# A change to a kernel

A Trainium2 kernel in Tile for eight cores. Each change is traced through the code before it is run; then its result is given, and at the end why.

## The inputs

From the reference program:

~~~python
D_MODEL = 1024
BATCH = 1
SEQ = 256
DEPTH = 2
N_MIXERS = 2
N_ATTN_LAYERS = (DEPTH + 1) // 2
N_RET_LAYERS = DEPTH // 2
NORM_EPS = 1e-6
N_NORMS = 6
D_FF = 2816
DILATED_GROUPS = ((128, 1), (512, 4), (2048, 16))
N_GROUPS = len(DILATED_GROUPS)
H_A = 16
DH_A = 64
D_A = H_A * DH_A
ATTN_IN_COLS = N_GROUPS * 3 * D_A
BLK = 64
NEG_INF = -1e30
NUM_BUCKETS = 32
REL_MAX_DISTANCE = 1024
H_R = 4
DK_R = D_MODEL // H_R
DV_R = 2 * D_MODEL // H_R
D_V = H_R * DV_R
RET_IN_COLS = 2 * H_R * DK_R + 3 * D_V
RET_CHUNK = 128
ROPE_BASE = 10000.0
kernel_name = "hybrid_dilated_attn_retention_macaron"
_drawn_inputs = setup_float32
def setup_float32(seed: int = 0) -> dict:
    key = jax.random.key(0)
    ks = jax.random.split(key, 12)
    f32 = jnp.float32
    x = jax.random.normal(ks[0], (BATCH, SEQ, D_MODEL), f32)
    norm_gains = 1.0 + 0.05 * jax.random.normal(ks[1], (DEPTH, N_NORMS, D_MODEL), f32)
    ffn_w_gate = jax.random.normal(ks[2], (DEPTH, 2, D_MODEL, D_FF), f32) * D_MODEL ** -0.5
    ffn_w_up = jax.random.normal(ks[3], (DEPTH, 2, D_MODEL, D_FF), f32) * D_MODEL ** -0.5
    ffn_w_down = jax.random.normal(ks[4], (DEPTH, 2, D_FF, D_MODEL), f32) * D_FF ** -0.5
    attn_w_in = jax.random.normal(ks[5], (N_ATTN_LAYERS, D_MODEL, ATTN_IN_COLS), f32) * D_MODEL ** -0.5
    attn_w_out = jax.random.normal(ks[6], (N_ATTN_LAYERS, D_A, D_MODEL), f32) * D_A ** -0.5
    rel_bias = 0.5 * jax.random.normal(ks[7], (N_GROUPS * H_A, NUM_BUCKETS), f32)
    ret_w_in = jax.random.normal(ks[8], (N_RET_LAYERS, D_MODEL, RET_IN_COLS), f32) * D_MODEL ** -0.5
    ret_w_out = jax.random.normal(ks[9], (N_RET_LAYERS, D_V, D_MODEL), f32) * D_V ** -0.5
    base = -(5.0 + jnp.arange(H_R, dtype=f32)) * math.log(2.0)
    ret_decay_logit = base[None, None, :] + 0.1 * jax.random.normal(ks[10], (N_RET_LAYERS, 2, H_R), f32)
    return {"x": x, "norm_gains": norm_gains, "ffn_w_gate": ffn_w_gate, "ffn_w_up": ffn_w_up,
            "ffn_w_down": ffn_w_down, "attn_w_in": attn_w_in, "attn_w_out": attn_w_out,
            "rel_bias": rel_bias, "ret_w_in": ret_w_in, "ret_w_out": ret_w_out,
            "ret_decay_logit": ret_decay_logit}
def setup_float32(seed=0):
    import zlib
    import numpy as np
    out = dict(_drawn_inputs(seed))
    spreads = {}
    factors = {}
    for name, (base, spread) in spreads.items():
        noise = np.random.default_rng([zlib.crc32(name.encode()), seed]).standard_normal(out[name].shape)
        drawn = base * np.exp(spread * noise) if base else spread * noise
        out[name] = __import__('jax').numpy.asarray(drawn.astype(out[name].dtype))
    for name, factor in factors.items():
        out[name] = (out[name] * factor).astype(out[name].dtype)
    return out
def setup_inputs():
    return {k: jnp.asarray(v).astype(jnp.bfloat16) for k, v in setup_float32(0).items()}
~~~

## The kernel

This version passes the check below.

~~~python
import math
import numpy as np
import concourse.bass as bass
import concourse.tile as tile
from concourse import mybir
G8 = [list(range(8))]
BF = mybir.dt.bfloat16
F32 = mybir.dt.float32
I32 = mybir.dt.int32
A = mybir.AluOpType
AF = mybir.ActivationFunctionType
AX = mybir.AxisListType
EPS = 1e-6
MAGIC = 1597463007.0
_C = (1.87625699, -1.25139632, 0.375139998)
CR = _C[2]
K0, K1 = _C[0] / CR, _C[1] / CR
D = 1024
FF = 352
CH = ((0, 128), (128, 128), (256, 96))
def input_shard_spec():
    c8 = ("core_a", "core_b", "hbm")
    return {
        "ffn_w_gate": (None, None, None, c8),
        "ffn_w_up": (None, None, None, c8),
        "ffn_w_down": (None, None, c8, None),
        "attn_w_out": (None, c8, None),
        "ret_w_out": (None, ("core_a", "core_b"), None),
        "ret_decay_logit": (None, None, ("core_a", "core_b")),
    }
def _bf16(a):
    import ml_dtypes
    return np.ascontiguousarray(np.asarray(a, dtype=np.float32).astype(ml_dtypes.bfloat16))
def _buckets(rel):
    half, max_exact = 16, 8
    n = np.abs(rel)
    large = max_exact + (np.log(np.maximum(n, 1) / max_exact) / np.log(1024 / max_exact) * (half - max_exact)).astype(
        np.int64
    )
    large = np.minimum(large, half - 1)
    return (rel > 0) * half + np.where(n < max_exact, n, large)
def _bias_table():
    variants = [(0, -1), (0, 0), (0, 1), (1, 0), (2, 0)]
    out = np.zeros((33, 5, 256), np.float32)
    dil = (1, 4, 16)
    for v, (g, sh) in enumerate(variants):
        for m in range(256):
            delta = 2 * (m - 127) + sh
            ok = delta % dil[g] == 0 and abs(delta) <= 64 * dil[g] and m < 255
            if ok:
                out[int(_buckets(np.array([delta]))[0]), v, m] = 1.0
            else:
                out[32, v, m] = -1e30
    return out
def _rope_tables():
    inv = 1.0 / (10000.0 ** np.linspace(0.0, 1.0, 128))
    inv = inv.astype(np.float32)
    out = np.zeros((2, 128, 2, 128), np.float32)
    for t in range(2):
        pos = (2 * np.arange(128) + t).astype(np.float32)
        ang = (inv[:, None] * pos[None, :]).astype(np.float32)
        out[t, :, 0] = np.cos(ang.astype(np.float64))
        out[t, :, 1] = np.sin(ang.astype(np.float64))
    return out
def _decay_tables():
    out = np.zeros((2, 128, 4, 2, 128), np.float32)
    j = np.arange(128)[:, None]
    i = np.arange(128)[None, :]
    for t in range(2):
        for s in range(2):
            diff = 2 * (i - j) + t - s
            out[t, :, 0, s] = np.maximum(diff, 0)
            out[t, :, 1, s] = (diff >= 0) / 16.0
            out[t, :, 2, s] = np.maximum(-diff, 0)
            out[t, :, 3, s] = (diff <= 0) / 16.0
    return out
def kernel(tc: tile.TileContext, ins: dict, outs: list) -> None:
    nc = tc.nc
    consts = dict(
        bias=nc.inline_tensor(_bf16(_bias_table().reshape(33, 1280)), name="bias_onehot"),
        rope=nc.inline_tensor(np.ascontiguousarray(_rope_tables().reshape(256, 256)), name="rope_tab"),
        decay=nc.inline_tensor(_bf16(_decay_tables().reshape(256, 1024)), name="decay_tab"),
        ident=nc.inline_tensor(
            _bf16(np.concatenate([np.eye(128), np.eye(128)[::-1]], axis=1)), name="ident_tab"
        ),
    )
    with (
        tc.sbuf_pool(name="wts", bufs=1) as wp,
        tc.sbuf_pool(name="wk", bufs=2) as wk,
        tc.psum_pool(name="ps", bufs=1) as ps,
        tc.tile_pool(name="dr", bufs=1, space=bass.MemoryType.DRAM) as dr,
        tc.manual_schedule(
            engines={mybir.EngineType.PE, mybir.EngineType.DVE, mybir.EngineType.Activation}
        ),
    ):
        _body(tc, ins, outs, consts, wp, wk, ps, dr)
def _body(tc, ins, outs, consts, wp, wk, ps, dr):
    nc = tc.nc
    PE, V, S, Gp, SY = nc.tensor, nc.vector, nc.scalar, nc.gpsimd, nc.sync
    pid = SY.partition_id()
    own_t = SY.snap(pid % 2)
    head = SY.snap(pid // 2)
    flight = []
    def ld(out, in_, depth=3):
        d = SY.dma_start(out=out, in_=in_)
        if len(flight) >= depth:
            tc.add_manual_dep(
                d.ins,
                flight[-depth],
                mybir.DependencyInfo(mybir.DependencyClass.Sync, mybir.DependencyReason.DATA),
                reason="loads in flight",
            )
        flight.append(d.ins.name)
    xin = wp.tile([128, 2, D], BF, name="xin")
    xsrc = ins["x"][0].rearrange("(i t) d -> i t d", t=2)
    ld(xin[:, 0], xsrc[:, 0], 9)
    idt = wp.tile([128, 256], BF, name="idt")
    ld(idt[:], consts["ident"][:, :], 9)
    ident, flip = idt[:, 0:128], idt[:, 128:256]
    dl = wp.tile([1, 2], BF, name="dl")
    ld(dl[:], ins["ret_decay_logit"][0].rearrange("a b -> b a"), 9)
    ld(xin[:, 1], xsrc[:, 1], 9)
    graw = wp.tile([128, 12, 8], BF, name="graw")
    gsrc = ins["norm_gains"].rearrange("l n (p k) -> p (l n) k", k=8)
    with nc.allow_non_contiguous_dma(reason="small gain table"):
        ld(graw[:, 0:1], gsrc[:, 0:1], 9)
    wg, wu, wd = {}, {}, {}
    queue = []
    def ldq(out, in_):
        queue.append((out, in_))
    def pump(n, after=None):
        for _ in range(min(n, len(queue))):
            out, in_ = queue.pop(0)
            d = SY.dma_start(out=out, in_=in_)
            if after is not None:
                tc.add_manual_dep(
                    d.ins,
                    after.ins.name,
                    mybir.DependencyInfo(mybir.DependencyClass.Sync, mybir.DependencyReason.DATA),
                    reason="loads follow an exchange",
                )
    def load_ffn(l, f, ld, extra=None):
        slot = l * 2 + f if l * f == 0 else 0
        g_ = wp.tile([128, 8, FF], BF, name=f"wg{l}{f}", tag=f"wg{slot}")
        u_ = wp.tile([128, 8, FF], BF, name=f"wu{l}{f}", tag=f"wu{slot}")
        d_ = wp.tile([128, 3, D], BF, name=f"wd{l}{f}", tag=f"wd{slot}")
        for dst, src in ((g_, ins["ffn_w_gate"]), (u_, ins["ffn_w_up"])):
            sv = src[l, f].rearrange("(p k) f -> p k f", k=8)
            for k in range(0, 8, 4):
                ld(dst[:, k : k + 4], sv[:, k : k + 4])
        if extra is not None:
            extra()
        ds_ = ins["ffn_w_down"][l, f]
        for c, (c0, n) in enumerate(CH):
            ld(d_[:n, c], ds_[c0 : c0 + n])
        wg[l, f], wu[l, f], wd[l, f] = g_, u_, d_
    xown = wp.tile([32, D], BF, name="xown")
    oh = wp.tile([33, 1280], BF, name="oh")
    rb = wp.tile([33, 3, 2], BF, name="rb")
    V.memset(rb[32:33], 1.0)
    def load_small():
        ld(xown[:], ins["x"][0, bass.ds(pid * 32, 32), :], 9)
        ld(oh[:], consts["bias"][:, :], 9)
        with nc.allow_non_contiguous_dma(reason="small tables"):
            for g in range(3):
                ld(rb[0:32, g], ins["rel_bias"][bass.ds(pid * 2 + 16 * g, 2), :].rearrange("r b -> b r"), 9)
            ld(graw[:, 1:12], gsrc[:, 1:12], 9)
    load_ffn(0, 0, lambda o, i: ld(o, i, 9), load_small)
    wqkv = wp.tile([128, 9, 8, 128], BF, name="wqkv")
    qsrc = ins["attn_w_in"][0].rearrange("(p k) (c f) -> p c k f", k=8, f=1024)
    for n, c in enumerate((1, 0, 4, 3, 7, 6, 2, 5, 8)):
        (ldq if n >= 4 else ld)(wqkv[:, c], qsrc[:, c, :, bass.ds(pid * 128, 128)])
    wao = wp.tile([128, D], BF, name="wao")
    bias = wp.tile([128, 2, 6, 128], BF, name="bias")
    scr = dr.tile([10, 256], BF, name="scr")
    tbs = wp.tile([2, 5, 256], BF, name="tbs")
    def load_bias():
        SY.dma_start(out=scr[:].rearrange("(h v) m -> h v m", h=2), in_=tbs[:])
        for h in range(2):
            SY.dma_start(
                out=bias[:, h, 0:5],
                in_=bass.AP(scr[:].tensor, scr[:].offset + h * 1280, [[1, 128], [256, 5], [1, 128]]),
            )
    def queue_rest():
        ldq(wao[:], ins["attn_w_out"][0])
        load_ffn(0, 1, ldq)
        ldq(dtab[:], consts["decay"][bass.ds(own_t * 128, 128), :].rearrange("p (c s n) -> p c s n", c=4, s=2))
        load_ffn(1, 0, ldq)
        ldq(rtab[:], consts["rope"][:, :].rearrange("(t p) (c n) -> p t c n", t=2, c=2))
        ldq(rtq[:], consts["rope"][bass.ds(own_t * 128, 128), :].rearrange("p (c n) -> p c n", c=2))
        rsrc = ins["ret_w_in"][0].rearrange("(p k) f -> p k f", k=8)
        for t_, base, n in ((wrk, 1024, 256), (wrv, 2048, 512), (wrq, 0, 256), (wrf, 4096, 512), (wrb, 6144, 512)):
            step = 1024 // n
            for k in range(0, 8, step):
                ldq(t_[:, k : k + step], rsrc[:, k : k + step, bass.ds(head * n + base, n)])
        for c in range(4):
            ldq(wro[:, c], ins["ret_w_out"][0, c * 128 : c * 128 + 128])
        load_ffn(1, 1, ldq)
    rtab = wp.tile([128, 2, 2, 128], F32, name="rtab")
    rtq = wp.tile([128, 2, 128], F32, name="rtq")
    dtab = wp.tile([128, 4, 2, 128], BF, name="dtab")
    wrq = wp.tile([128, 8, 256], BF, name="wrq")
    wrk = wp.tile([128, 8, 256], BF, name="wrk")
    wrr = wp.tile([128, 3, 8, 512], BF, name="wrr")
    wrv, wrf, wrb = (wrr[:, i] for i in range(3))
    wro = wp.tile([128, 4, D], BF, name="wro")
    ones = wp.tile([128, 128], BF, name="ones")
    V.memset(ones[:], 1.0 / D)
    one = wp.tile([128, 128], BF, name="one")
    V.memset(one[:], 1.0)
    onesf = wp.tile([128, 128], F32, name="onesf")
    V.memset(onesf[:], 1.0)
    onef = onesf[0:1, 0:1]
    epsr = wp.tile([1, 128], F32, name="epsr")
    V.memset(epsr[:], EPS)
    onerow = onesf[0:1, 0:16]
    def warm(n):
        pw = ps.tile([128, 4, 128], F32, name="pw", tag="gu", bufs=3)
        for i in range(n):
            PE.matmul(
                pw[:], ones[:], ones[:].unsqueeze(1).to_broadcast([128, 4, 128]), start=(i == 0), stop=(i == n - 1)
            )
    def table(func, after):
        d = S.preload_act_table(func)
        if after is not None:
            tc.add_manual_dep(
                d.ins,
                after.ins.name,
                mybir.DependencyInfo(mybir.DependencyClass.NoSync, mybir.DependencyReason.DATA),
                reason="table order",
            )
    def newton(m, n, fill=()):
        fill = list(fill)
        def tmp(nm):
            return wk.tile([128, n], F32, name=nm, tag=f"{nm}_{n}")
        def gap():
            if fill:
                fill.pop(0)()
        y, a, z, p1, r = (tmp(x) for x in ("nw_y", "nw_a", "nw_z", "nw_p", "nw_r"))
        V.tensor_scalar(
            out=y[:].bitcast(I32), in0=m.bitcast(I32), scalar1=-0.5, scalar2=MAGIC, op0=A.mult, op1=A.add
        )
        V.tensor_tensor(out=a[:], in0=y[:], in1=y[:], op=A.mult)
        V.tensor_tensor(out=z[:], in0=a[:], in1=m, op=A.mult)
        gap()
        V.scalar_tensor_tensor(out=p1[:], in0=z[:], scalar=K1, in1=z[:], op0=A.add, op1=A.mult)
        gap()
        V.scalar_tensor_tensor(out=r[:], in0=p1[:], scalar=K0, in1=y[:], op0=A.add, op1=A.mult)
        while fill:
            gap()
        return r
    table(AF.Exp, None)
    warm(5)
    pdl = ps.tile([128, 2], F32, name="pdl", tag="st", bufs=2)
    PE.matmul(pdl[:], one[0:1, :], dl[:], start=True, stop=True)
    edl = wp.tile([128, 2], F32, name="edl")
    d = S.activation(out=edl[:], in_=pdl[:], func=AF.Exp)
    table(AF.Ln, d)
    lg = wp.tile([128, 2], F32, name="lg")
    d = S.activation(out=lg[:], in_=edl[:], func=AF.Ln, scale=-1.0, bias=1.0)
    gain = wp.tile([128, 12, 8], F32, name="gain")
    V.tensor_copy(gain[:, 0], graw[:, 0])
    def gb(l, n):
        return gain[:, l * 6 + n].unsqueeze(2)
    def gb2(l, n):
        return gain2[:, l * 6 + n].unsqueeze(2)
    def new_hm():
        return wk.tile([128, 2, 8, 128], BF, name="hm")
    def kj(hm, t, k):
        return hm[:, t].rearrange("p r (k j) -> p r k j", k=8)[:, :, k, :]
    def jk(hm, t, k):
        return hm[:, t].rearrange("p r (j k) -> p (r j) k", k=8)[:, :, k]
    hm0 = wk.tile([128, 8, 2, 128], BF, name="hm")
    for t in range(2):
        src = xin[:, t].rearrange("i (p k) -> i k p", k=8)
        for hf in range(2):
            tag, bufs = (("dn", 2), ("dn", 2), ("sm", 1), ("st", 2))[t * 2 + hf]
            pt = ps.tile([128, 4, 128], BF, name="pt", tag=tag, bufs=bufs)
            for k in range(4):
                PE.transpose(pt[:, k], src[:, hf * 4 + k], ident)
            if hf == 0:
                V.tensor_tensor(
                    out=hm0[:, 0:4, t], in0=pt[:], in1=gain[:, 0, 0:4].unsqueeze(2).to_broadcast([128, 4, 128]),
                    op=A.mult,
                )
            else:
                for k in range(4):
                    d = S.activation(
                        out=hm0[:, 4 + k, t], in_=pt[:, k], func=AF.Copy, scale=gain[:, 0, 4 + k : 5 + k]
                    )
        if t == 0:
            warm(2)
    ssq = wp.tile([128, 2], F32, name="ssq")
    xsq, xsq2 = (wrr[:, i, 0:2].rearrange("p a b -> p (a b)") for i in range(2))
    d = S.activation(out=xsq, in_=xin[:, 0], func=AF.Square, accum_out=ssq[:, 0:1])
    table(AF.Silu, d)
    V.scalar_tensor_tensor(
        out=xsq2, in0=xin[:, 1], scalar=1.0, in1=xin[:, 1], op0=A.mult, op1=A.mult, accum_out=ssq[:, 1:2]
    )
    ms0 = wp.tile([128, 2], F32, name="ms0")
    V.tensor_scalar(out=ms0[:], in0=ssq[:], scalar1=1.0 / D, scalar2=EPS, op0=A.mult, op1=A.add)
    r0 = newton(ms0[:], 2)
    r0d = wk.tile([128, 2, 128], F32, name="r0d", tag="f256", bufs=5)
    for t in range(2):
        V.tensor_scalar(out=r0d[:, t], in0=ident, scalar1=r0[:, t : t + 1], scalar2=None, op0=A.mult)
    for i, f in ((1, 0.5 * CR), (2, 1.0), (3, CR), (4, 1.0), (5, 0.5 * CR), (6, 1.0), (7, 0.5 * CR), (8, 1.0),
                 (9, CR), (10, 1.0), (11, 0.5 * CR)):
        Gp.tensor_scalar(out=gain[:, i], in0=graw[:, i], scalar1=f, scalar2=None, op0=A.mult)
    gain2 = wp.tile([128, 11, 8], F32, name="gain2")
    Gp.tensor_tensor(out=gain2[:], in0=gain[:, 0:11], in1=gain[:, 1:12], op=A.mult)
    def exchange(dst, src, stream, **how):
        with tc.collective(replica_groups=G8, shared_outs=[dst], sems=1, stream=stream) as cc:
            (sem,) = cc.sems
            inc = cc.remote_dma_broadcast_einops(dst, src, remote_sem=sem, **how)
            cc.wait_inc(sem, inc, acquire=[dst])
    def a2a(part, t):
        recv = wk.tile([128, 8, 128], BF, name=f"recv{t}", bufs=1)
        exchange(recv[:], part[:].rearrange("p s k j -> p s (k j)"), f"s{t}", rearrange="R p S f -> S p R f")
        return recv
    def ag(dst, src, stream):
        exchange(dst, src, stream, repeat="R p f -> S p R f")
    def evict_part(pds, part):
        ev = []
        for q in range(2):
            o = part[:, :, q * 4 : q * 4 + 4, :].rearrange("p s k j -> p k s j")
            i = pds[q][:].rearrange("p k (s j) -> p k s j", s=8)
            ev.append(V.tensor_copy(o, i) if q == 0 else S.activation(out=o, in_=i, func=AF.Copy))
        return ev
    def new_pds():
        return [ps.tile([128, 4, 128], F32, name=f"pd{q}", tag="dn", bufs=2) for q in range(2)]
    xT = [None, None]
    def own_rows():
        pto = ps.tile([128, 8, 32], BF, name="pto", tag="st", bufs=2)
        osrc = xown[:].rearrange("r (p k) -> r k p", k=8)
        for k in range(8):
            PE.transpose(pto[:, k], osrc[:, k], ident[0:32, 0:32])
        for t in range(2):
            x_ = wk.tile([128, 8, 16], F32, name=f"xT{t}")
            V.tensor_copy(x_[:], pto[:].rearrange("p k (j t) -> p t k j", t=2)[:, t])
            xT[t] = x_
    B3 = [128, 8, 16]
    def mean_sq(src, t, eps):
        st = ps.tile([128, 16], F32, name="st", tag="st", bufs=2)
        PE.matmul(st[:], epsr[:], eps, start=True, stop=False)
        sq = wk.tile(B3, BF, name=f"sq{t}")
        S.activation(out=sq[:], in_=src, func=AF.Square)
        def mm():
            for k in range(8):
                PE.matmul(st[:], ones[:], sq[:, k], start=False, stop=(k == 7))
            return st
        return mm
    def residual_gain(t, pre):
        xg = wk.tile(B3, F32, name=f"xg{t}", bufs=1)
        Gp.tensor_tensor(out=xg[:], in0=xT[t][:], in1=gb(*pre).to_broadcast(B3), op=A.mult)
        return xg
    def chain(t, recv, slots, post, pre, m_prev, nxt, mixer=False, loads=0):
        hm, s, ms = nxt
        if pre is not None:
            xg = residual_gain(t, pre)
        sm = ps.tile(B3, F32, name="sm", tag="sm", bufs=1)
        for n, r in enumerate(slots):
            PE.matmul(
                sm[:], ident, recv[:, r].rearrange("p (k j) -> p k j", k=8),
                start=(n == 0), stop=(n == len(slots) - 1),
            )
        mm = mean_sq(sm[:], t, onerow if m_prev is None else m_prev[0:1, :])
        if pre is not None:
            hgg = wk.tile(B3, F32, name=f"hgg{t}", bufs=1)
            V.tensor_tensor(out=hgg[:], in0=sm[:], in1=gb2(*post).to_broadcast(B3), op=A.mult)
        hg = wk.tile(B3, F32, name=f"hg{t}", bufs=1)
        V.tensor_tensor(out=hg[:], in0=sm[:], in1=gb(*post).to_broadcast(B3), op=A.mult)
        fill = yield
        st = mm()
        rs = newton(st[:], 16, fill or ())
        rb_ = rs[:].unsqueeze(1).to_broadcast(B3)
        if pre is not None:
            hr2 = wk.tile(B3, F32, name=f"hr2{t}", bufs=1)
            V.tensor_tensor(out=hr2[:], in0=hgg[:], in1=rb_, op=A.mult)
            snd = wk.tile([128, 128], BF, name=f"snd{t}")
            so = snd[:].rearrange("p (j k) -> p k j", k=8) if mixer else snd[:].rearrange("p (k j) -> p k j", k=8)
            d = V.tensor_tensor(out=so, in0=hr2[:], in1=xg[:], op=A.add)
            ag(hm[:, t], snd[:], f"s{t}")
            pump(loads, d)
        yield
        hr = wk.tile(B3, F32, name=f"hr{t}", bufs=1)
        V.tensor_tensor(out=hr[:], in0=hg[:], in1=rb_, op=A.mult)
        x_ = wk.tile(B3, F32 if pre is not None else BF, name=f"xT{t}" if pre is not None else f"xo{t}")
        V.tensor_tensor(out=x_[:], in0=hr[:], in1=xT[t][:], op=A.add)
        xT[t] = x_
        if pre is not None:
            mm2 = mean_sq(x_[:], t, onerow)
        yield
        if pre is not None:
            st2 = mm2()
        fill = yield
        if pre is not None:
            r2 = newton(st2[:], 16, fill or ())
            ag(s[:, t], r2[:], f"q{t}")
            S.copy(ms[t][:], st2[0:1, :])
        yield
    def run(gen):
        for _ in gen:
            pass
    def out_rows(t):
        row = wk.tile([16, 128, 8], BF, name="row")
        for hf in range(2):
            pr = ps.tile([16, 4, 128], BF, name="pr", tag="gu", bufs=3)
            for k in range(4):
                PE.transpose(pr[:, k], xT[t][:, hf * 4 + k], ident)
            o = row[:, :, hf * 4 : hf * 4 + 4].rearrange("r p k -> r k p")
            if hf == 0:
                V.tensor_copy(o, pr[:])
            else:
                S.activation(out=o, in_=pr[:], func=AF.Copy)
        big = (wqkv, wrr)[t][0:16].rearrange("p a b c -> p (a b c)")[:, 0 : 8 * D]
        every = big.rearrange("p (r d) -> p r d", r=8)
        ag(every, row[:].rearrange("r p k -> r (p k)"), f"s{t}")
        SY.dma_start(out=outs[0][0].rearrange("(r j t) d -> t j r d", r=8, t=2)[t], in_=every)
    def new_stage():
        return (
            new_hm(),
            wk.tile([128, 2, 8, 16], F32, name="sall"),
            [wk.tile([1, 16], F32, name=f"ms{t}") for t in range(2)],
        )
    def gate_up(l, f, t, stage):
        hm, s, _ = stage
        h = wk.tile([128, 3, 128], BF, name=f"h{t}")
        sb = s[:, t].rearrange("p r j -> p (r j)")
        pgs, sls = {}, {}
        def mm(c, which):
            c0, n = CH[c]
            if which == 0:
                pgs[c] = ps.tile([128, 2, 128], F32, name="pg", tag="gu", bufs=3)
            w_ = (wg, wu)[which][l, f]
            for k in range(8):
                PE.matmul(pgs[c][:n, which], w_[:, k, c0 : c0 + n], kj(hm, t, k), start=(k == 0), stop=(k == 7))
        def gs(c):
            n = CH[c][1]
            gs_ = wk.tile([128, 128], F32, name="gs", tag="gs", bufs=3)
            V.tensor_tensor(out=gs_[:n], in0=pgs[c][:n, 0], in1=sb[:n], op=A.mult)
            sls[c] = wk.tile([128, 128], BF, name="sl", tag="sl", bufs=3)
            S.activation(out=sls[c][:n], in_=gs_[:n], func=AF.Silu, scale=CR)
        def hh(c):
            n = CH[c][1]
            V.tensor_tensor(out=h[:n, c], in0=pgs[c][:n, 1], in1=sls[c][:n], op=A.mult)
        return mm, gs, hh, h
    def down_mm(pds, l, f, h, c):
        c0, n = CH[c]
        wv = wd[l, f][:n, c].rearrange("q (p k) -> q k p", k=8)
        for kk in range(8):
            PE.matmul(
                pds[kk // 4][:, kk % 4], wv[:, kk], h[:n, c],
                start=(c == 0 and kk % 4 == 0), stop=(c == 2 and kk % 4 == 3),
            )
    def down_out(pds, t, loads):
        part = wk.tile([128, 8, 8, 16], BF, name=f"part{t}", bufs=1)
        ev = evict_part(pds, part)
        recv = a2a(part, t)
        pump(loads, ev[-1])
        return recv
    def down(l, f, t, h, loads=0):
        pds = new_pds()
        for c in range(3):
            down_mm(pds, l, f, h, c)
        return down_out(pds, t, loads)
    def half(l, f, t, stage, other, early, loads):
        mm, gs, hh, h = gate_up(l, f, t, stage)
        order = [(c, w_) for c in range(3) for w_ in range(2)]
        for u in order[:early]:
            mm(*u)
        next(other)
        for u in order[early : early + 1]:
            mm(*u)
        other.send([lambda: gs(0)])
        for u in order[early + 1 :]:
            mm(*u)
        gs(1)
        hh(0)
        next(other)
        gs(2)
        hh(1)
        pds = new_pds()
        down_mm(pds, l, f, h, 0)
        hh(2)
        down_mm(pds, l, f, h, 1)
        next(other)
        down_mm(pds, l, f, h, 2)
        next(other)
        return down_out(pds, t, loads)
    def ffn(l, f, stage, p1, post, pre, mixer=False, loads=0, out_rows=None):
        nxt = new_stage() if pre is not None else (None, None, None)
        rc0 = half(l, f, 0, stage, p1, 2, loads)
        n0 = chain(0, rc0, range(8), post, pre, stage[2][0], nxt, mixer, loads)
        rc1 = half(l, f, 1, stage, n0, 4, loads)
        if out_rows is not None:
            out_rows(0)
        n1 = chain(1, rc1, range(8), post, pre, stage[2][1], nxt, mixer, loads)
        return nxt, n1
    stage0 = new_stage()
    stage = new_stage()
    s0 = stage0[1][:].rearrange("p t r j -> p (t r j)")
    pgs = [ps.tile([128, 2, 256], F32, name="pg0", tag="gu", bufs=3) for _ in CH]
    for k in range(8):
        for c, (c0, n) in enumerate(CH):
            PE.matmul(
                pgs[c][:n, 0], wg[0, 0][:, k, c0 : c0 + n], hm0[:, k].rearrange("p t n -> p (t n)"),
                start=(k == 0), stop=(k == 7),
            )
    own_rows()
    prs = ps.tile([128, 256], F32, name="prs", tag="sm", bufs=1)
    PE.matmul(prs[:], onesf[:], r0d[:].rearrange("p t n -> p (t n)"), start=True, stop=True)
    V.tensor_copy(s0, prs[:])
    hh = wk.tile([128, 3, 2, 128], BF, name="hh", bufs=1)
    sl0 = []
    for g, v0, nv in ((0, 0, 2), (0, 2, 1), (1, 3, 1), (2, 4, 1)):
        pb = ps.tile([2, 512], F32, name="pb", tag="st", bufs=2)
        PE.matmul(pb[:, : nv * 256], rb[:, g], oh[:, v0 * 256 : (v0 + nv) * 256], start=True, stop=True)
        S.activation(
            out=tbs[:, v0 : v0 + nv], in_=pb[:, : nv * 256].rearrange("p (v m) -> p v m", v=nv), func=AF.Copy
        )
    pus = []
    for c, (c0, n) in enumerate(CH):
        gs = wk.tile([128, 256], F32, name="gs0", tag="f256", bufs=5)
        V.tensor_tensor(out=gs[:n], in0=pgs[c][:n, 0], in1=s0[:n], op=A.mult)
        sl = wk.tile([128, 256], BF, name="sl0", bufs=3)
        dsl = S.activation(out=sl[:n], in_=gs[:n], func=AF.Silu, scale=CR)
        sl0.append(sl)
    for c, (c0, n) in enumerate(CH):
        pu = ps.tile([128, 256], F32, name="pu", tag=("dn", "dn", "sm")[c], bufs=(2, 2, 1)[c])
        for k in range(8):
            PE.matmul(
                pu[:n], wu[0, 0][:, k, c0 : c0 + n], hm0[:, k].rearrange("p t n -> p (t n)"),
                start=(k == 0), stop=(k == 7),
            )
        V.tensor_tensor(out=hh[:n, c].rearrange("p t n -> p (t n)"), in0=pu[:n], in1=sl0[c][:n], op=A.mult)
    table(AF.Exp, dsl)
    mms = [mean_sq(xT[t][:], t, onerow) for t in range(2)]
    rc0 = down(0, 0, 0, hh[:, :, 0], 2)
    for t in range(2):
        st2 = mms[t]()
        S.copy(stage0[2][t][:], st2[0:1, :])
    n0 = chain(0, rc0, range(8), (0, 1), (0, 2), stage0[2][0], stage, True, 1)
    rc1 = down(0, 0, 1, hh[:, :, 1], 1)
    p1 = chain(1, rc1, range(8), (0, 1), (0, 2), stage0[2][1], stage, True, 1)
    queue_rest()
    next(n0)
    load_bias()
    run(n0)
    hm, s, ms = stage
    qT = wp.tile([128, 3, 2, 128], BF, name="qT")
    kT = wp.tile([128, 3, 2, 128], BF, name="kT")
    vv = wp.tile([128, 2, 384], BF, name="vv")
    def s_column(row):
        pc = ps.tile([128, 1], F32, name="pc", tag="st", bufs=2)
        PE.matmul(pc[:], row, onef, start=True, stop=True)
        sc_ = wk.tile([128, 1], F32, name="scol", bufs=4)
        V.tensor_scalar(out=sc_[:], in0=pc[:], scalar1=CR, scalar2=None, op0=A.mult)
        return sc_
    def qk(t, g, tag, bufs):
        st_ = s[:, t].rearrange("p r j -> p (r j)")
        pq = ps.tile([128, 2, 128], F32, name="pq", tag=tag, bufs=bufs)
        for w_ in (1, 0):
            for k in range(8):
                PE.matmul(pq[:, w_], wqkv[:, g * 3 + w_, k], jk(hm, t, k), start=(k == 0), stop=(k == 7))
        def ev(w_):
            V.scalar_tensor_tensor(
                out=(kT if w_ else qT)[:, g, t], in0=pq[:, w_], scalar=CR if w_ else 0.125 * CR, in1=st_,
                op0=A.mult, op1=A.mult,
            )
        return [lambda: ev(1), lambda: ev(0)]
    def values(t):
        pv = ps.tile([128, 3, 128], F32, name="pv", tag="dn", bufs=2)
        for g in range(3):
            for k in range(8):
                PE.matmul(
                    pv[:, g], jk(hm, t, k), wqkv[:, g * 3 + 2, k], start=(g == 0 and k == 0), stop=(g == 2 and k == 7)
                )
        scol = s_column(s[0:1, t].rearrange("p r j -> p (r j)"))
        return S.activation(out=vv[:, t], in_=pv[:].rearrange("p g f -> p (g f)"), func=AF.Copy, scale=scol[:])
    diags, pTs, pds_ = {}, {}, {}
    def bias_of(t, h, c):
        return bias[:, h, (1, 2, 3, 4)[c] if t == 0 else (0, 1, 3, 4)[c]]
    KT = ((0, 0), (0, 1), (1, None), (2, None))
    def scores(t, h):
        hs_ = slice(h * 64, h * 64 + 64)
        sc = ps.tile([128, 4, 128], F32, name="sc", tag="gu", bufs=3)
        if t == 0:
            PE.matmul(sc[:], flip, bias[:, h, 1:5], start=True, stop=False)
        else:
            bv = bias[:, h].rearrange("p (a b) n -> p a (b n)", a=2)[:, :, 0:256]
            PE.matmul(sc[:].rearrange("p (a b) n -> p a (b n)", a=2), flip, bv, start=True, stop=False)
        PE.matmul(sc[:, 0:2], qT[hs_, 0, t], kT[hs_, 0], start=False, stop=False)
        PE.matmul(sc[:, 2], qT[hs_, 1, t], kT[hs_, 1, t], start=False, stop=False)
        PE.matmul(sc[:, 3], qT[hs_, 2, t], kT[hs_, 2, t], start=False, stop=True)
        nm = wk.tile([128, 1], F32, name="nm", bufs=4)
        V.reduce_max(out=nm[:], in_=sc[:].rearrange("p a b -> p (a b)"), axis=AX.X)
        dg = wk.tile([128, 128], BF, name="dg", bufs=4)
        V.tensor_scalar(out=dg[:], in0=ident, scalar1=nm[:], scalar2=-1.0, op0=A.mult, op1=A.mult)
        diags[t, h] = dg
    def scores_t(t, h):
        hs_ = slice(h * 64, h * 64 + 64)
        sc = ps.tile([128, 4, 128], F32, name="sct", tag="gu", bufs=3)
        for c, (g, kt) in enumerate(KT):
            PE.matmul(sc[:, c], bias_of(t, h, c), flip, start=(c == 0), stop=False)
            PE.matmul(sc[:, c], kT[hs_, g, t if kt is None else kt], qT[hs_, g, t], start=False, stop=False)
        pds_[t, h] = sc
    def probs(t, h):
        sc = pds_[t, h]
        PE.matmul(sc[:], one[:], diags[t, h][:].unsqueeze(1).to_broadcast([128, 4, 128]), start=False, stop=True)
        pT = wk.tile([128, 4, 128], BF, name="pT", tag="b512", bufs=8)
        d = S.activation(
            out=pT[:].rearrange("p a b -> p (a b)"), in_=sc[:].rearrange("p a b -> p (a b)"), func=AF.Exp
        )
        pTs[t, h] = pT
        return d
    pos = {}
    def weighted(t, h):
        if h == 0:
            pos[t] = ps.tile([128, 2, 128], F32, name="po", tag="dn", bufs=2)
        hs_ = slice(h * 64, h * 64 + 64)
        for c in range(4):
            PE.matmul(pos[t][hs_, 1], one[:, 0:64], pTs[t, h][:, c], start=(c == 0), stop=False)
        for c, (g, kt) in enumerate(KT):
            PE.matmul(
                pos[t][hs_, 0], vv[:, t if kt is None else kt, g * 128 + h * 64 : g * 128 + h * 64 + 64],
                pTs[t, h][:, c], start=False, stop=(c == 3),
            )
        if h == 1:
            rec = wk.tile([128, 128], F32, name="rec")
            V.reciprocal(out=rec[:], in_=pos[t][:, 1])
            V.tensor_tensor(out=oT[:, t], in0=pos[t][:, 0], in1=rec[:], op=A.mult)
    def out_proj(t):
        part = wk.tile([128, 8, 8, 16], BF, name=f"part{t}", bufs=1)
        pds = [ps.tile([128, 4, 128], F32, name=f"pda{q}", tag="gu", bufs=3) for q in range(2)]
        wv = wao[:].rearrange("q (p k) -> q k p", k=8)
        for kk in range(8):
            PE.matmul(pds[kk // 4][:, kk % 4], wv[:, kk], oT[:, t], start=True, stop=True)
        ev = evict_part(pds, part)
        r = a2a(part, t)
        pump(2, ev[-1])
        return r, ev[-1]
    oT = wp.tile([128, 2, 128], BF, name="oT")
    nxt = new_stage()
    next(p1)
    e0 = qk(0, 0, "gu", 3)
    next(p1)
    e1 = qk(0, 1, "gu", 3)
    for e in e0:
        e()
    next(p1)
    e2 = qk(0, 2, "gu", 3)
    for e in e1:
        e()
    next(p1)
    next(p1)
    for e in e2:
        e()
    vev = values(0)
    pump(10, vev)
    def now(ev):
        for e in ev:
            e()
    now(qk(1, 0, "dn", 2))
    scores(0, 0)
    now(qk(1, 1, "dn", 2))
    scores(0, 1)
    scores_t(0, 0)
    now(qk(1, 2, "dn", 2))
    probs(0, 0)
    scores_t(0, 1)
    values(1)
    probs(0, 1)
    scores(1, 0)
    weighted(0, 0)
    scores(1, 1)
    scores_t(1, 0)
    weighted(0, 1)
    probs(1, 0)
    scores_t(1, 1)
    rc0, _ = out_proj(0)
    n0 = chain(0, rc0, range(8), (0, 3), (0, 4), None, nxt, loads=2)
    probs(1, 1)
    weighted(1, 0)
    weighted(1, 1)
    rc1, dev = out_proj(1)
    p1 = chain(1, rc1, range(8), (0, 3), (0, 4), None, nxt, loads=2)
    next(n0)
    next(n0)
    dmask = wp.tile([128, 2, 2, 128], F32, name="dmask")
    for dd in range(2):
        ex = wk.tile([128, 2, 128], F32, name="ex", tag="f256", bufs=5)
        dex = S.activation(out=ex[:], in_=dtab[:, 2 * dd], func=AF.Exp, scale=lg[:, dd : dd + 1])
        V.tensor_tensor(out=dmask[:, dd], in0=ex[:], in1=dtab[:, 2 * dd + 1], op=A.mult)
    table(AF.Silu, dex)
    run(n0)
    stage = nxt
    stage, p1 = ffn(0, 1, stage, p1, (0, 5), (1, 0), loads=3)
    stage, p1 = ffn(1, 0, stage, p1, (1, 1), (1, 2), True, loads=3)
    hm, s, ms = stage
    rkT = wp.tile([128, 2, 2, 128], BF, name="rkT")
    rqT = wp.tile([128, 2, 128], BF, name="rqT")
    rv = wp.tile([128, 2, 512], BF, name="rv")
    T2 = [128, 2, 128]
    def rope(pk, tab, scale, out):
        ts_ = wk.tile(T2, F32, name="rt", tag="f256", bufs=5)
        V.tensor_tensor(out=ts_[:], in0=tab, in1=scale.unsqueeze(1).to_broadcast(T2), op=A.mult)
        a_ = wk.tile(T2, F32, name="ra", tag="f256", bufs=5)
        V.tensor_tensor(out=a_[:], in0=pk[:], in1=ts_[:, 0].unsqueeze(1).to_broadcast(T2), op=A.mult)
        b_ = wk.tile(T2, F32, name="rb_", tag="f256", bufs=5)
        V.tensor_tensor(out=b_[:], in0=pk[:], in1=ts_[:, 1].unsqueeze(1).to_broadcast(T2), op=A.mult)
        V.tensor_tensor(out=out[0], in0=a_[:, 0], in1=b_[:, 1], op=A.subtract)
        V.tensor_tensor(out=out[1], in0=b_[:, 0], in1=a_[:, 1], op=A.add)
    def key(t, c, pk):
        for k in range(8):
            PE.matmul(pk[:, c], wrk[:, k, c * 128 : c * 128 + 128], jk(hm, t, k), start=(k == 0), stop=(k == 7))
    def value(t):
        pv = ps.tile([128, 512], F32, name="prv", tag="dn", bufs=2)
        for k in range(8):
            PE.matmul(pv[:], jk(hm, t, k), wrv[:, k], start=(k == 0), stop=(k == 7))
        return pv
    def value_out(t, pv):
        scol = s_column(s[0:1, t].rearrange("p r j -> p (r j)"))
        S.activation(out=rv[:, t], in_=pv[:], func=AF.Copy, scale=scol[:])
    pidv = V.partition_id()
    ot = V.snap(pidv % 2)
    next(p1)
    pk = ps.tile(T2, F32, name="pk", tag="gu", bufs=3)
    key(0, 0, pk)
    next(p1)
    key(0, 1, pk)
    next(p1)
    pv = value(0)
    run(p1)
    rope(pk, rtab[:, 0], s[:, 0].rearrange("p r j -> p (r j)"), [rkT[:, c, 0] for c in range(2)])
    value_out(0, pv)
    hmo = wp.tile([128, 8, 128], BF, name="hmo")
    V.tensor_copy(hmo[:].unsqueeze(1), hm[:, bass.ds(ot, 1)])
    def hmo_k(k):
        return hmo[:].rearrange("p r (j k) -> p (r j) k", k=8)[:, :, k]
    pk = ps.tile(T2, F32, name="pk", tag="gu", bufs=3)
    key(1, 0, pk)
    key(1, 1, pk)
    pq = ps.tile(T2, F32, name="prq", tag="gu", bufs=3)
    for c in range(2):
        for k in range(8):
            PE.matmul(pq[:, c], wrq[:, k, c * 128 : c * 128 + 128], hmo_k(k), start=(k == 0), stop=(k == 7))
    so = wp.tile([128, 8, 16], F32, name="so")
    V.tensor_copy(so[:].unsqueeze(1), s[:, bass.ds(ot, 1)])
    rope(pk, rtab[:, 1], s[:, 1].rearrange("p r j -> p (r j)"), [rkT[:, c, 1] for c in range(2)])
    rope(pq, rtq[:], so[:].rearrange("p r j -> p (r j)"), [rqT[:, c] for c in range(2)])
    pv = value(1)
    value_out(1, pv)
    scol = s_column(so[0:1].rearrange("p r j -> p (r j)"))
    sg = [wk.tile([128, 512], BF, name=f"sg{dd}", tag="b512", bufs=8) for dd in range(2)]
    def gate(dd, w_):
        for hf in range(2):
            pg = ps.tile([128, 256], F32, name="prg", tag="gu", bufs=3)
            for k in range(8):
                PE.matmul(pg[:], hmo_k(k), w_[:, k, hf * 256 : hf * 256 + 256], start=(k == 0), stop=(k == 7))
            S.activation(out=sg[dd][:, hf * 256 : hf * 256 + 256], in_=pg[:], func=AF.Silu, scale=scol[:])
    gate(0, wrf)
    pS = ps.tile(T2, F32, name="pS", tag="gu", bufs=3)
    for s_i in range(2):
        for c in range(2):
            PE.matmul(pS[:, s_i], rkT[:, c, s_i], rqT[:, c], start=(c == 0), stop=(c == 1))
    ams = []
    for dd in range(2):
        am = wk.tile(T2, BF, name="am")
        V.tensor_tensor(out=am[:], in0=pS[:], in1=dmask[:, dd], op=A.mult)
        ams.append(am)
    pys = []
    mv = wp.tile([128, 2, 2], F32, name="mv")
    for dd in range(2):
        py = ps.tile([128, 512], F32, name="py", tag="dn", bufs=2)
        for s_i in range(2):
            PE.matmul(py[:], ams[dd][:, s_i], rv[:, s_i], start=(s_i == 0), stop=(s_i == 1))
        bs = wk.tile([128, 6], F32, name="bs")
        V.bn_stats(out=bs[:], in_=py[:])
        V.bn_aggr(out=mv[:, dd], in_=bs[:])
        pys.append(py)
    gate(1, wrb)
    mvar = wp.tile([128, 2], F32, name="mvar")
    V.tensor_scalar(out=mvar[:], in0=mv[:, :, 1], scalar1=EPS, scalar2=None, op0=A.add)
    rr = newton(mvar[:], 2)
    rs2 = wp.tile([128, 2], F32, name="rs2")
    V.tensor_scalar(out=rs2[:], in0=rr[:], scalar1=CR, scalar2=None, op0=A.mult)
    yn = []
    for dd in range(2):
        y_ = wk.tile([128, 512], BF, name="yn", tag="b512", bufs=8)
        V.tensor_scalar(
            out=y_[:], in0=pys[dd][:], scalar1=mv[:, dd, 0:1], scalar2=rs2[:, dd : dd + 1],
            op0=A.subtract, op1=A.mult,
        )
        yn.append(y_)
    zz = [wk.tile([128, 512], BF, name=f"zz{dd}", tag="b512", bufs=8) for dd in range(2)]
    for dd in range(2):
        for hf in range(2):
            sl_ = slice(hf * 256, hf * 256 + 256)
            V.tensor_tensor(out=zz[dd][:, sl_], in0=yn[dd][:, sl_], in1=sg[dd][:, sl_], op=A.mult)
    yT = wp.tile([128, 4, 128], BF, name="yT")
    for hf in range(2):
        pT = ps.tile([128, 2, 128], F32, name="pyT", tag="dn", bufs=2)
        for c in range(2):
            cc_ = slice((hf * 2 + c) * 128, (hf * 2 + c) * 128 + 128)
            for dd in range(2):
                PE.matmul(pT[:, c], zz[dd][:, cc_], ident, start=(dd == 0), stop=(dd == 1))
        if hf == 0:
            V.tensor_copy(yT[:, 0:2], pT[:])
        else:
            S.activation(out=yT[:, 2:4], in_=pT[:], func=AF.Copy)
    part = wk.tile([128, 8, 8, 16], BF, name="part0", bufs=1)
    pds = new_pds()
    for kk in range(8):
        for c in range(4):
            wv = wro[:, c].rearrange("q (p k) -> q k p", k=8)
            PE.matmul(pds[kk // 4][:, kk % 4], wv[:, kk], yT[:, c], start=(c == 0), stop=(c == 3))
    ev = evict_part(pds, part)
    recv = a2a(part, 0)
    pump(99, ev[-1])
    nxt = new_stage()
    n0 = chain(0, recv, [2 * hh for hh in range(4)], (1, 3), (1, 4), None, nxt)
    p1 = chain(1, recv, [2 * hh + 1 for hh in range(4)], (1, 3), (1, 4), None, nxt)
    run(n0)
    _, p1 = ffn(1, 1, nxt, p1, (1, 5), None, out_rows=out_rows)
    run(p1)
    out_rows(1)
~~~

## The check

Each version is built for the chip and then run in the instruction-level simulator with its race detector on. The run must end, and the outputs must be finite and agree with the reference within bounds. A version can fail by a data race, a semaphore race, a deadlock, NaN or inf, wrong values, a read of memory that it has not written, or a refusal by the build. The simulator fills memory that was never written with NaN and refuses most reads of bytes that still belong to an earlier tile. Tile gives a tile its slot at its first write; tiles of one tag take their slots in the order in which the code first writes them, while other ready work may be reordered; a deadlock over slots is found when the kernel is built.

## Change 1, to the kernel above

~~~diff
--- before.py
+++ after.py
@@ -90,7 +90,9 @@
         tc.psum_pool(name="ps", bufs=1) as ps,
         tc.tile_pool(name="dr", bufs=1, space=bass.MemoryType.DRAM) as dr,
         tc.manual_schedule(
-            engines={mybir.EngineType.PE, mybir.EngineType.DVE, mybir.EngineType.Activation}
+            engines={
+                mybir.EngineType.PE, mybir.EngineType.DVE, mybir.EngineType.Activation, mybir.EngineType.SP
+            }
         ),
     ):
         _body(tc, ins, outs, consts, wp, wk, ps, dr)
@@ -169,18 +171,14 @@
     wqkv = wp.tile([128, 9, 8, 128], BF, name="wqkv")
     qsrc = ins["attn_w_in"][0].rearrange("(p k) (c f) -> p c k f", k=8, f=1024)
     for n, c in enumerate((1, 0, 4, 3, 7, 6, 2, 5, 8)):
-        (ldq if n >= 4 else ld)(wqkv[:, c], qsrc[:, c, :, bass.ds(pid * 128, 128)])
-    wao = wp.tile([128, D], BF, name="wao")
+        (ldq if n >= 5 else ld)(wqkv[:, c], qsrc[:, c, :, bass.ds(pid * 128, 128)])
     bias = wp.tile([128, 2, 6, 128], BF, name="bias")
     scr = dr.tile([10, 256], BF, name="scr")
     tbs = wp.tile([2, 5, 256], BF, name="tbs")
-    def load_bias():
-        SY.dma_start(out=scr[:].rearrange("(h v) m -> h v m", h=2), in_=tbs[:])
+    wao = wp.tile([128, D], BF, name="wao")
+    def queue_bias():
         for h in range(2):
-            SY.dma_start(
-                out=bias[:, h, 0:5],
-                in_=bass.AP(scr[:].tensor, scr[:].offset + h * 1280, [[1, 128], [256, 5], [1, 128]]),
-            )
+            ldq(bias[:, h, 0:5], bass.AP(scr[:].tensor, scr[:].offset + h * 1280, [[1, 128], [256, 5], [1, 128]]))
     def queue_rest():
         ldq(wao[:], ins["attn_w_out"][0])
         load_ffn(0, 1, ldq)
@@ -241,13 +239,12 @@
             out=y[:].bitcast(I32), in0=m.bitcast(I32), scalar1=-0.5, scalar2=MAGIC, op0=A.mult, op1=A.add
         )
         V.tensor_tensor(out=a[:], in0=y[:], in1=y[:], op=A.mult)
+        gap()
         V.tensor_tensor(out=z[:], in0=a[:], in1=m, op=A.mult)
         gap()
         V.scalar_tensor_tensor(out=p1[:], in0=z[:], scalar=K1, in1=z[:], op0=A.add, op1=A.mult)
         gap()
         V.scalar_tensor_tensor(out=r[:], in0=p1[:], scalar=K0, in1=y[:], op0=A.add, op1=A.mult)
-        while fill:
-            gap()
         return r
     table(AF.Exp, None)
     warm(5)
@@ -319,6 +316,9 @@
         return recv
     def ag(dst, src, stream):
         exchange(dst, src, stream, repeat="R p f -> S p R f")
+    def evict_bank(pds, part, q, fn):
+        o = part[:, :, q * 4 : q * 4 + 4, :].rearrange("p s k j -> p k s j")
+        return fn(o, pds[q][:].rearrange("p k (s j) -> p k s j", s=8))
     def evict_part(pds, part):
         ev = []
         for q in range(2):
@@ -369,23 +369,35 @@
             V.tensor_tensor(out=hgg[:], in0=sm[:], in1=gb2(*post).to_broadcast(B3), op=A.mult)
         hg = wk.tile(B3, F32, name=f"hg{t}", bufs=1)
         V.tensor_tensor(out=hg[:], in0=sm[:], in1=gb(*post).to_broadcast(B3), op=A.mult)
-        fill = yield
+        fill = list((yield) or ())
+        def gap():
+            if fill:
+                fill.pop(0)()
         st = mm()
-        rs = newton(st[:], 16, fill or ())
+        rs = newton(st[:], 16, fill[:3])
+        fill = fill[3:]
+        gap()
         rb_ = rs[:].unsqueeze(1).to_broadcast(B3)
+        hr = wk.tile(B3, F32, name=f"hr{t}", bufs=1)
+        x_ = wk.tile(B3, F32 if pre is not None else BF, name=f"xT{t}" if pre is not None else f"xo{t}")
         if pre is not None:
             hr2 = wk.tile(B3, F32, name=f"hr2{t}", bufs=1)
             V.tensor_tensor(out=hr2[:], in0=hgg[:], in1=rb_, op=A.mult)
+            Gp.tensor_tensor(out=hr[:], in0=hg[:], in1=rb_, op=A.mult)
+            gap()
             snd = wk.tile([128, 128], BF, name=f"snd{t}")
             so = snd[:].rearrange("p (j k) -> p k j", k=8) if mixer else snd[:].rearrange("p (k j) -> p k j", k=8)
             d = V.tensor_tensor(out=so, in0=hr2[:], in1=xg[:], op=A.add)
             ag(hm[:, t], snd[:], f"s{t}")
             pump(loads, d)
+            while fill:
+                gap()
         yield
-        hr = wk.tile(B3, F32, name=f"hr{t}", bufs=1)
-        V.tensor_tensor(out=hr[:], in0=hg[:], in1=rb_, op=A.mult)
-        x_ = wk.tile(B3, F32 if pre is not None else BF, name=f"xT{t}" if pre is not None else f"xo{t}")
-        V.tensor_tensor(out=x_[:], in0=hr[:], in1=xT[t][:], op=A.add)
+        if pre is not None:
+            Gp.tensor_tensor(out=x_[:], in0=hr[:], in1=xT[t][:], op=A.add)
+        else:
+            V.tensor_tensor(out=hr[:], in0=hg[:], in1=rb_, op=A.mult)
+            V.tensor_tensor(out=x_[:], in0=hr[:], in1=xT[t][:], op=A.add)
         xT[t] = x_
         if pre is not None:
             mm2 = mean_sq(x_[:], t, onerow)
@@ -463,35 +475,36 @@
         for c in range(3):
             down_mm(pds, l, f, h, c)
         return down_out(pds, t, loads)
-    def half(l, f, t, stage, other, early, loads):
+    def half(l, f, t, stage, other, loads):
         mm, gs, hh, h = gate_up(l, f, t, stage)
         order = [(c, w_) for c in range(3) for w_ in range(2)]
-        for u in order[:early]:
+        for u in order[:3]:
             mm(*u)
         next(other)
-        for u in order[early : early + 1]:
-            mm(*u)
-        other.send([lambda: gs(0)])
-        for u in order[early + 1 :]:
-            mm(*u)
-        gs(1)
-        hh(0)
-        next(other)
-        gs(2)
-        hh(1)
+        mm(*order[3])
+        def last():
+            mm(*order[4])
+            mm(*order[5])
+            gs(2)
+        other.send([lambda: gs(0), lambda: gs(1), lambda: hh(0), last, lambda: hh(1), lambda: hh(2)])
         pds = new_pds()
         down_mm(pds, l, f, h, 0)
-        hh(2)
+        next(other)
         down_mm(pds, l, f, h, 1)
         next(other)
         down_mm(pds, l, f, h, 2)
+        part = wk.tile([128, 8, 8, 16], BF, name=f"part{t}", bufs=1)
+        evict_bank(pds, part, 0, S.copy)
+        ev = evict_bank(pds, part, 1, S.copy)
+        recv = a2a(part, t)
+        pump(loads, ev)
         next(other)
-        return down_out(pds, t, loads)
+        return recv
     def ffn(l, f, stage, p1, post, pre, mixer=False, loads=0, out_rows=None):
         nxt = new_stage() if pre is not None else (None, None, None)
-        rc0 = half(l, f, 0, stage, p1, 2, loads)
+        rc0 = half(l, f, 0, stage, p1, loads)
         n0 = chain(0, rc0, range(8), post, pre, stage[2][0], nxt, mixer, loads)
-        rc1 = half(l, f, 1, stage, n0, 4, loads)
+        rc1 = half(l, f, 1, stage, n0, loads)
         if out_rows is not None:
             out_rows(0)
         n1 = chain(1, rc1, range(8), post, pre, stage[2][1], nxt, mixer, loads)
@@ -506,19 +519,21 @@
                 pgs[c][:n, 0], wg[0, 0][:, k, c0 : c0 + n], hm0[:, k].rearrange("p t n -> p (t n)"),
                 start=(k == 0), stop=(k == 7),
             )
-    own_rows()
-    prs = ps.tile([128, 256], F32, name="prs", tag="sm", bufs=1)
-    PE.matmul(prs[:], onesf[:], r0d[:].rearrange("p t n -> p (t n)"), start=True, stop=True)
-    V.tensor_copy(s0, prs[:])
+    prs = ps.tile([128, 256], F32, name="prs", tag="st", bufs=2)
     hh = wk.tile([128, 3, 2, 128], BF, name="hh", bufs=1)
+    pus = []
+    for c, (c0, n) in enumerate(CH):
+        pu = ps.tile([128, 256], F32, name="pu", tag=("dn", "dn", "sm")[c], bufs=(2, 2, 1)[c])
+        for k in range(8):
+            PE.matmul(
+                pu[:n], wu[0, 0][:, k, c0 : c0 + n], hm0[:, k].rearrange("p t n -> p (t n)"),
+                start=(k == 0), stop=(k == 7),
+            )
+        pus.append(pu)
+        if c == 0:
+            PE.matmul(prs[:], onesf[:], r0d[:].rearrange("p t n -> p (t n)"), start=True, stop=True)
+            V.tensor_copy(s0, prs[:])
     sl0 = []
-    for g, v0, nv in ((0, 0, 2), (0, 2, 1), (1, 3, 1), (2, 4, 1)):
-        pb = ps.tile([2, 512], F32, name="pb", tag="st", bufs=2)
-        PE.matmul(pb[:, : nv * 256], rb[:, g], oh[:, v0 * 256 : (v0 + nv) * 256], start=True, stop=True)
-        S.activation(
-            out=tbs[:, v0 : v0 + nv], in_=pb[:, : nv * 256].rearrange("p (v m) -> p v m", v=nv), func=AF.Copy
-        )
-    pus = []
     for c, (c0, n) in enumerate(CH):
         gs = wk.tile([128, 256], F32, name="gs0", tag="f256", bufs=5)
         V.tensor_tensor(out=gs[:n], in0=pgs[c][:n, 0], in1=s0[:n], op=A.mult)
@@ -526,25 +541,27 @@
         dsl = S.activation(out=sl[:n], in_=gs[:n], func=AF.Silu, scale=CR)
         sl0.append(sl)
     for c, (c0, n) in enumerate(CH):
-        pu = ps.tile([128, 256], F32, name="pu", tag=("dn", "dn", "sm")[c], bufs=(2, 2, 1)[c])
-        for k in range(8):
-            PE.matmul(
-                pu[:n], wu[0, 0][:, k, c0 : c0 + n], hm0[:, k].rearrange("p t n -> p (t n)"),
-                start=(k == 0), stop=(k == 7),
-            )
-        V.tensor_tensor(out=hh[:n, c].rearrange("p t n -> p (t n)"), in0=pu[:n], in1=sl0[c][:n], op=A.mult)
+        V.tensor_tensor(out=hh[:n, c].rearrange("p t n -> p (t n)"), in0=pus[c][:n], in1=sl0[c][:n], op=A.mult)
+    own_rows()
+    for g, v0, nv in ((0, 0, 2), (0, 2, 1), (1, 3, 1), (2, 4, 1)):
+        pb = ps.tile([2, 512], F32, name="pb", tag="gu", bufs=3)
+        PE.matmul(pb[:, : nv * 256], rb[:, g], oh[:, v0 * 256 : (v0 + nv) * 256], start=True, stop=True)
+        S.activation(
+            out=tbs[:, v0 : v0 + nv], in_=pb[:, : nv * 256].rearrange("p (v m) -> p v m", v=nv), func=AF.Copy
+        )
     table(AF.Exp, dsl)
     mms = [mean_sq(xT[t][:], t, onerow) for t in range(2)]
-    rc0 = down(0, 0, 0, hh[:, :, 0], 2)
+    SY.dma_start(out=scr[:].rearrange("(h v) m -> h v m", h=2), in_=tbs[:])
+    queue_bias()
+    queue_rest()
+    rc0 = down(0, 0, 0, hh[:, :, 0], 1)
     for t in range(2):
         st2 = mms[t]()
         S.copy(stage0[2][t][:], st2[0:1, :])
     n0 = chain(0, rc0, range(8), (0, 1), (0, 2), stage0[2][0], stage, True, 1)
     rc1 = down(0, 0, 1, hh[:, :, 1], 1)
     p1 = chain(1, rc1, range(8), (0, 1), (0, 2), stage0[2][1], stage, True, 1)
-    queue_rest()
     next(n0)
-    load_bias()
     run(n0)
     hm, s, ms = stage
     qT = wp.tile([128, 3, 2, 128], BF, name="qT")
~~~

### Trace

1. Hunks in the diff's order.
 - `manual_schedule` gains `EngineType.SP`, so SP issues in written order.
 - The `wqkv` loads are split at `n >= 5` instead of 4. `wao` moves down. `load_bias` becomes `queue_bias`, two `ldq` entries reading `scr` into `bias`.
 - `newton`: one more `gap()`; the closing `while fill` is removed.
 - `evict_bank` is added.
 - `chain`: the fill list is split between `newton` and later gaps; `hr` and `x_` go to `Gp` when `pre` is set.
 - `half`: six lambdas are sent; the direct calls of `gs(1)`, `hh(0)`, `gs(2)`, `hh(1)`, `hh(2)` go; both banks are evicted by `S.copy`.
 - First layer: `prs` moves to tag `st`, `pb` to tag `gu`; the `pu` matmuls move ahead; `own_rows` comes later; the `scr` write and queue calls come before `down`.

2. Queue order under in-order SP. Left after the direct loads are `wqkv` c = 6, 2, 5, 8, then bias h = 0, 1, then `wao`, then seven for ffn(0,1). The pumps before `values(0)` are `down` 1, `down` 1, n0 1, p1 1, which is four, so exactly the four `wqkv` parts. `qk(0,2)` needs c = 6, pumped first; `values(0)` needs 2, 5, 8, all written by then. `pump(10, vev)` moves 2 + 1 + 7 = 10, so `bias` is written before `scores(0, 0)` reads it. The `scr` write, from `tbs`, is issued before `queue_bias()`, and Tile tracks `scr`. Closed.

3. Later pumps: `out_proj` 2 + 2 and the chains 2 + 2 make 8: `dtab` plus the seven of ffn(1,0). `out_proj(0)` already covers `dtab`, before `dmask` reads it. ffn(0,1) and ffn(1,0) pump 12 each, 24; the retention tables and weights need 2 + 2 + 4 + 2 + 4 + 4 + 4 = 22. Enough. The (1,1) weights reuse slot 0 and arrive by `pump(99)`, after the last (0,0) matmul.

4. First-layer PSUM slots. The `gu` tag holds three `pgs`, freed by the three `gs0` multiplies, which precede the first `pb` matmul. Four `pb` tiles rotate through three slots, each freed by its Copy. `prs` follows `pdl` and one `pt` in `st` (bufs=2); the Exp frees `pdl`. `pto` follows, freed by the `xT` copies, and then the two `mean_sq` accumulators. The `pu` tiles take dn, dn, sm, whose `pt` tiles were evicted when `hm0` was built. No cycle among the printed lines.

5. The new `Gp` operations: `hr` reads `hg` and `rs`, `x_` reads `hr` and `xT`; all are SBUF tiles from `wk`. GpSimd may not touch PSUM, and none of these is there. `S.copy` reads the PSUM `pds` into bf16 SBUF; legal.

6. Generator steps in `half`: `next`, `send`, `next`, `next`, `next` make five resumptions against five yields in `chain`. The counts agree.

7. Are all six sent lambdas run? Take `half(0, 1, 0)` with p1 whose `pre` is (0, 4). `fill[:3]` gives `newton` gs(0), gs(1), hh(0), and it has three gaps: after `a`, after `z`, after `p1`. All three run. `fill = fill[3:]` leaves `last`, hh(1), hh(2). The `gap()` after `newton` runs `last`, with the chunk 2 matmuls and gs(2). Inside `if pre is not None:` the gap after `hr2` runs hh(1), and `while fill: gap()` runs hh(2). All of `h` is written before `down_mm(..., 1)` and `down_mm(..., 2)`.

8. Which `other` has `pre` None? `ffn(1, 1, nxt, p1, (1, 5), None, ...)` makes `n0 = chain(0, rc0, range(8), post, pre, ...)` with `pre` None, and next runs `half(1, 1, 1, stage, n0, loads)`. The first half of that call uses p1 with `pre` (1, 4) and is complete. In the second, `send` delivers six lambdas: three go in `newton`, the unconditional `gap()` runs `last`, and `[hh(1), hh(2)]` remains. The `gap()` after `hr2` and the `while fill` both sit inside `if pre is not None:`, so they are skipped and `yield` is reached. The later `fill = yield` is resumed by plain `next`, which replaces the list by None. Is there another call of hh(1) or hh(2)? `half` no longer calls them directly, and the old `while fill` in `newton` is gone.

9. Consequence: the h1 tile of (1,1) gets only `hh(0)`, writing `h[:128, 0]`. Then `down_mm(pds, l, f, h, 1)` uses `h[:n, c]` as the moving operand with c = 1, n = 128, columns that no instruction has written for this tile. `down_mm(..., 2)` reads `h[:96, 2]` likewise. `h` comes from `wk` with bufs=2 and name `h1`; the earlier users are (0,1) and (1,0), so the third takes the slot of an earlier tile, whose bytes remain there. The simulator refuses this read of bytes still belonging to an earlier tile; were the slot fresh, they would be never written. Both are the same class of failure.

10. Remaining places: `pgs[1]` and `pgs[2]` in this half are then never read on their up half, which releases them at their last access and blocks nothing. `out_rows(0)` needs `xT[0]`, written at the third resumption. `sls[1]` and `sls[2]` are written and unused; harmless. The engine that carries the collective's DMAs and waits is not printed, so an SP ordering cycle through it cannot be judged.

11. Ranking: steps 2 to 6 close on printed lines. Step 8 is certain on every schedule, since it is Python control flow at build time. The forecast is a refused read of unwritten columns of `h1` in the last FFN's second half, before any output value can be compared.

Verdict before the run: it reads memory that it has not written, or goes out of bounds (chance of passing: 3 in 100).

### Result

The version read memory that it had not written, or went out of bounds.

~~~text
concourse.bass_interp.WorkerFailure: Worker process crashed during simulation: 1 (exit code 1), 2 (exit code 1), 3 (exit code 1), 4 (exit code 1), 5 (exit code 1), 6 (exit code 1), 7 (exit code 1), 8 (exit code 1)
Worker 1 raised RuntimeError: Attempt to read data for sbuf tensor h1_2389 (id: 391) accessed memory that's potentially conflicting with
- h1_1244 (line 439, id: 195)
(The other wor
~~~

## Trying a fix

Steps 8 and 9 found this fault. `h1_2389`, the `h1` tile of `half(1, 1, 1, ...)`, gets only `hh(0)`; `down_mm` reads the rest, still bytes of earlier `h1_1244`. The message is cut. The drain loop must run for either `pre`, before the `yield` that precedes `down_mm` of chunk 1.

~~~diff
--- before.py
+++ after.py
@@ -391,6 +391,6 @@
             ag(hm[:, t], snd[:], f"s{t}")
             pump(loads, d)
-            while fill:
-                gap()
+        while fill:
+            gap()
         yield
         if pre is not None:
~~~

With `pre` None, three closures run in `newton`, `last` runs in the next `gap()`, and the moved loop runs `hh(1)` and `hh(2)` before `send` returns, so all chunks of `h` are written. The other chains keep their order, since the loop still ends their branch. PSUM use is unchanged: `last` took the third `gu` slot already. The risk left is a race or wrong value in the tail, such as `out_rows`, that the crash hid. Chance of passing: 85 in 100.

The patched version passed the check.

The run confirms that draining the list for either value of `pre` is enough: `h1` is fully written and no hidden fault shows in the simulator; the patched version was not run on a chip. The patch cures the fault. It adds no order to chains whose `pre` is set and gives up no part of the change. No other printed sender hands over closures, so there is no second place to mend.

## Why change 1 failed

The rule is that an instruction, in most cases and here for a matmul, may read only bytes that have been written for the tile it reads. The check states it: most reads of bytes that still belong to an earlier tile are refused.

Before the change, `half` called `hh(1)` and `hh(2)` itself, whatever chain it was given, and that protected these lines. The `while fill:` in `newton` did not: `half` sent only `gs(0)`, which the first `gap()` ran. It would have run whatever else was passed to `newton`, but the change passes it only `fill[:3]`.

A chip would be harmed too (not run): by the code, the matmuls would take stale activations for chunks 1 and 2 and give wrong output rows.

The trace in hindsight. The forecast was right. Step 8 decided it, and step 9 turned it into the refused read that the message reports. Both hold.

Recounted: six closures, four run; five yields; pumps of 4, 10, 8 and 24, the last against 22 retention table and weight loads; these agree with the code. One sentence of step 3 is not exact: 24 pumps against 22 loads leave two over, so the first two of the seven (1,1) loads go out before `pump(99)`, which carries the other five. All seven still come after the last (0,0) matmul, so the verdict does not change.

Step 10 left open whether SP order could form a cycle with the collectives. The patched version keeps SP in written order and passes, so the check finds none. Step 2 took Tile's tracking of `scr` as given; the patched version passes with the same reads.

To carry over. When work is moved into closures sent to a generator, count the places that run them on every branch of the receiver, including the last call with `pre` None, and check that each consumer's tile is fully written there.
